# A change to a kernel

A Trainium2 kernel in raw Bass. Each change is traced through the code before it is run; then its result is given, and at the end why.

## The inputs

From the reference program:

~~~python
D_MODEL = 1024
BATCH = 1
SEQ = 512
DEPTH = 2
CTX_LEN = 256
GRID_W = 64
D_MIX = D_MODEL
D_CONV = D_MIX // 2
CONV_WIDTH = 31
H_MLSTM = 4
D_MLSTM = D_MIX - D_CONV
HD_MLSTM = D_MLSTM // H_MLSTM
MLSTM_CHUNK = 64
N_GATES = 4
EVEN_IN = 2 * D_CONV + 4 * D_MLSTM + N_GATES * H_MLSTM
D_POOL = D_MIX // 4
POOL_WINDOWS = (2, 4, 8, 16)
POOL_GROUP = D_POOL // len(POOL_WINDOWS)
HEAD_DIM = 128
N_Q_HEADS = (D_MIX - D_POOL) // HEAD_DIM
N_KV_HEADS = 2
Q_PER_KV = N_Q_HEADS // N_KV_HEADS
D_Q = N_Q_HEADS * HEAD_DIM
D_KV = N_KV_HEADS * HEAD_DIM
ODD_IN = D_POOL + D_Q + 2 * D_KV
Q_BLOCK = 128
ROPE_THETA = 10000.0
D_FF = 256 * ((8 * D_MODEL // 3 + 255) // 256)
FFN_CONV_WIDTH = 3
N_EVEN = (DEPTH + 1) // 2
N_ODD = DEPTH // 2
EPS = 1e-6
ADA_STD = 0.5
kernel_name = 'hybrid_conv_mlstm_pool_gqa_dit_block'
~~~

The reference program's inputs, by name, type and shape:

~~~text
x: float32 [1, 512, 1024]
c: float32 [1, 1024]
ctx: float32 [1, 256, 1024]
c_ctx: float32 [1024]
ada_w: float32 [2, 1024, 6144]
ada_b: float32 [2, 6144]
mix_pre_g: float32 [2, 1024]
mix_post_g: float32 [2, 1024]
ffn_pre_g: float32 [2, 1024]
ffn_post_g: float32 [2, 1024]
ffn_w_in: float32 [2, 1024, 5632]
ffn_conv_w: float32 [2, 3, 2816]
ffn_w_out: float32 [2, 2816, 1024]
even_w_in: float32 [1, 1024, 3088]
even_w_out: float32 [1, 1024, 1024]
conv_dw_w: float32 [1, 31, 512]
conv_ln_g: float32 [1, 512]
conv_ln_b: float32 [1, 512]
mlstm_gate_b: float32 [1, 4, 4]
mlstm_norm_g: float32 [1, 512]
odd_w_in: float32 [1, 1024, 1536]
odd_w_out: float32 [1, 1024, 1024]
pool_w: float32 [1, 4, 64, 64]
pool_scale: float32 [1, 256]
q_norm_g: float32 [1, 128]
k_norm_g: float32 [1, 128]
~~~

## The kernel

This version passes the check below. Parts that the changes do not touch are left out, as marked.

~~~python
from collections import namedtuple
from contextlib import ExitStack
import numpy as np
import concourse.bass as bass
from concourse import mybir
F32 = mybir.dt.float32
F32R = mybir.dt.float32r
ALU = mybir.AluOpType
ACT = mybir.ActivationFunctionType
AX = mybir.AxisListType
P = 128
D = 1024
KD = D // P
LAT = 512
CTX = 256
T = LAT + CTX
NT = T // P
NL = LAT // P
# ... lines 19 to 41 left out
class Steps:
    def __init__(self, eng, sem):
        self.eng, self.sem, self.count, self.reg, self.per, self.first = eng, sem, 0, None, 0, 0
    def done(self, ins):
        self.count += 1
        ins.then_inc(self.sem, 1)
        return self.value()
    def value(self):
        return self.count if self.reg is None else self.reg * self.per + self.count
    def wait(self, value=None):
        self.eng.wait_ge(self.sem, self.value() if value is None else value)
# ... lines 53 to 74 left out
def token_stages():
    stages, tiles, granules, sums, squares, chain = {}, 0, 0, 0, 0, 0
    for name, nt, ktiles in (("out0", NT, KD), ("down00", NT, 8), ("down01", NT, 8), ("down02", NT, 6),
                             ("out1", NL, KD), ("down10", NL, 8), ("down11", NL, 8), ("down12", NL, 6)):
        edge = name in ("out0", "down02", "out1", "down12")
# ... lines 80 to 86 left out
EDGES = ("out0", "down02", "out1", "down12")
# ... lines 88 to 95 left out
BESIDE = {"out0": (2, 0, 8), "down00": (10, 0, 10)}
# ... lines 97 to 116 left out
ITEMS = [("S", 0, q) for q in range(6)]
# ... lines 118 to 121 left out
def build(nc, a, out):
    U, G, N_GRANULES = plan()
    TOK = token_stages()
    ctx = ExitStack()
    with ctx:
# ... lines 127 to 162 left out
        st, yroot, xroot = (small[:, 12 * q:12 * q + 12].rearrange("p (q j) -> p q j", q=2) for q in range(3))
        ysq = small[:, 36:48].rearrange("p (j q) -> p j q", q=2)
        xsq, eps, gate_b, mark = small[:, 48:54], small[:, 54:55], small[:, 55:57], small[:, 57:69]
        ADA = at[0]
# ... lines 167 to 193 left out
        SCR = A0 + 73728
# ... lines 195 to 199 left out
        junk_x = place("junk_x", [P, D], mybir.dt.bfloat16, offset=A0 + 47104)
        junk_0 = place("junk_0", [P, D], offset=H0)
        gates = [place("gates00", [P, 2, D], offset=A0), place("gates01", [P, 2, D], offset=ADA),
# ... lines 203 to 209 left out
        ada_d = place("ada_d", [P, 512], offset=SCR + 8224)
# ... lines 211 to 231 left out
        acc = ctx.enter_context(nc.psum_tensor("acc", [P, 2, 2, 2 * 512], F32))
# ... lines 233 to 247 left out
        tile_full, tile_free, part_used = sem("tile_full"), sem("tile_free"), sem("part_used")
        y_square, y_eps, y_root, y_gated = (sem(n) for n in ("y_square", "y_eps", "y_root", "y_gated"))
        x_new, x_root, x_scale, xn_ready = (sem(n) for n in ("x_new", "x_root", "x_scale", "xn_ready"))
# ... lines 251 to 289 left out
        def stream(j):
            return 0 if j < NL else 1
# ... lines 292 to 297 left out
        def tile_taken(eng, name, a, j):
            t = TOK[name]
            if a and j == t.nt - 1:
                psum_read(eng, U[name])
            else:
                eng.wait_ge(tile_free, t.tiles + a * t.nt + j + 1)
# ... lines 304 to 330 left out
        def _(sp):
# ... lines 332 to 416 left out
            for l in range(2):
                if l:
# ... lines 419 to 433 left out
                    sp.wait_ge(x_new, 2 * NT)
# ... lines 435 to 494 left out
            for j in range(NL):
                sp.wait_ge(x_new, TOK["down12"].chain + j + 1)
                sp.dma_start(out[0, j * P:(j + 1) * P], x[:, j, :]).then_inc(sem("out_done"), 16)
            sp.wait_ge(sem("out_done"), 16 * NL)
        def ada_columns(pe, u, i, c, of):
            pe.wait_ge(ada_used, 4 * c.seq + 8 + 4 * c.per_seq * i)
            for q in range(4):
                for e in range(len(c.vectors)):
                    at_ = 1008 + len(c.vectors) * q + e
                    last = nc.tensor.matmul(acc[:, u % 2, 0, at_:at_ + 1], of[e][:, q * P:(q + 1) * P], ones[:, 0:1],
                                            start=True, stop=True)
            return last
        def beside_columns(pe, name, e):
            pe.wait_ge(ada_used, 4 * (BESIDE[name][0] + e) + 8)
            for q in range(4):
                for x_ in range(2):
                    at_ = 8 * e + 2 * q + x_
                    last = nc.tensor.matmul(bank(1 - U[name] % 2, 1, 0)[:, at_:at_ + 1], sums_of[x_][:, q * P:(q + 1) * P],
                                            ones[:, 0:1], start=True, stop=True)
            last.then_inc(cols_used, 1)
        def product(pe, u, n, rhs, ready, segs=SEGS[T], i=0, ada=None, of=None, halves=(0, 1), amid=None):
            s = u % 2
            psum_free(pe, u, i)
            for part in range(2):
                slot = (n + part) % 4
                pe.wait_ge(low, n + part + 5 + 4 * i)
                for kk in range(4):
                    k = 4 * part + kk
                    ready(k)
                    for m in halves:
                        c = slice(m * P, (m + 1) * P)
                        for q, (w, x_) in enumerate(((w_hi, rhs[0]), (w_hi, rhs[1]), (w_lo, rhs[0]))):
                            for t0, t1 in segs:
                                last = nc.tensor.matmul(acc[:, s, m, t0:t1], w[:, slot, kk, c], x_[:, k, t0:t1],
# ... lines 529 to 531 left out
            if ada:
                last = ada_columns(pe, u, i, ada, of or sums_of)
            last.then_inc(unit_done, 1)
        def first_products(pe, u, n, rhs, segs, ready, between):
            for e, (t0, t1) in enumerate(segs):
                for x in range(2):
# ... lines 538 to 540 left out
                    for part in range(2):
# ... lines 542 to 546 left out
                        for kk in range(4):
                            k = 4 * part + kk
                            for m in range(2):
                                c = slice(m * P, (m + 1) * P)
                                for q, (w, x_) in enumerate(((0, rhs[0]), (0, rhs[1]), (1, rhs[0]))):
                                    last = nc.tensor.matmul(acc[:, s, m, t0:t1], w_of(m_)[w][:, kk, c], x_[:, k, t0:t1],
# ... lines 553 to 556 left out
        def turn(pe, name, j):
            q = TOK[name].chain + j
            pe.wait_ge(xn_ready, NT + q + 1)
            if j >= 2:
                pe.wait_ge(t_ready, KD + q - 1)
                pe.wait_ge(t_other, q - 1)
            for k in range(KD):
                last = nc.tensor.transpose(turned_bank(name, j, k), xn[j % 2][:, k * P:(k + 1) * P], ident[:, :])
            last.then_inc(turned, 1)
        def token_products(pe, name, lhs, ready):
            t, d, n = TOK[name], U[name], G[name]
            nt, half = t.nt, t.half
            def step(a, g, j):
                m_ = n + a * half + g
                for kk in range(2):
                    k = 2 * g + kk
                    for q, (w, x_) in enumerate(((w_hi, lhs[0]), (w_lo, lhs[0]), (w_hi, lhs[1]))):
                        last = nc.tensor.matmul(tile_bank(name, a, j), x_[:, k, j * P:(j + 1) * P],
# ... lines 575 to 578 left out
            for a in range(2):
                if a and t.edge:
                    for j in range(nt):
                        if j >= 2:
                            pe.wait_ge(tile_free, t.tiles + (j - 2 if j < 4 else nt + j - 2) + 1)
                        if j == 1 and name in BESIDE:
                            pe.wait_ge(cols_taken, list(BESIDE).index(name) + 1)
                        for g in range(half):
# ... lines 587 to 593 left out
                            if g == (0 if name[:3] == "out" else half - 1) and name != "down12" and j >= 2:
                                turn(pe, name, j - 2)
                    if name[:3] == "out":
                        turn(pe, name, nt - 2)
                    continue
                for g in range(half):
# ... lines 600 to 602 left out
                    for j in range(nt):
# ... lines 604 to 607 left out
                        if not g and a and j == 1 and name in BESIDE:
                            pe.wait_ge(cols_taken, list(BESIDE).index(name) + 1)
# ... lines 610 to 617 left out
        def _(pe):
# ... lines 619 to 664 left out
            for j in range(4):
                product(pe, U["conv"] + j, G["conv"] + 2 * j, h, always if j else lambda k: pe.wait_ge(h0_ready, k + 1),
                        ada=EVEN[j - 1] if j in (1, 2) else None, of=sums_even[j - 1] if j in (1, 2) else None)
# ... lines 668 to 673 left out
            for x_, row in enumerate((5, 0, 3, 4)):
                for j in range(NT):
                    c = (x_ * NT + j) * 8
# ... lines 677 to 709 left out
            def ada_part(hd, q):
                x_, half = divmod(q, 2)
                c = 944 + 4 * hd + 2 * x_
                if not x_:
                    pe.wait_ge(adam_full[half], 16 * (hd + 1))
                for kk in range(4):
                    last = nc.tensor.matmul(acc[:, 0, 1, c:c + 2], ada_m[:, half, kk, x_ * P:(x_ + 1) * P], cond[:, 4 * half + kk, :],
                                            start=False, stop=(half == 1 and kk == 3), skip_group_check=True)
                if x_:
                    last.then_inc(adam_used, 1)
            pending = None
            for z, (kind, hd, q) in enumerate(ITEMS):
# ... lines 722 to 724 left out
                if z >= 2:
                    was, of, q_ = ITEMS[z - 2]
                    if was == "S":
                        pe.wait_ge(sem("p_ready"), 16 * of + STEPS[q_][-1][0] + 1)
                    else:
                        pe.wait_ge(sem("merged_ready"), of + 1)
# ... lines 731 to 734 left out
                if kind == "S":
                    for t0, t1 in (SEGS[T] if ORDER[q] >= NL else SEGS[LAT]):
# ... lines 737 to 758 left out
            def tile_wait(name, e):
                pe.wait_ge(h_tile, TOK[name].chain + 2 * e + 2)
            def ffn(l, edge, tokens):
                segs, nt = SEGS[tokens], tokens // P
                for g, off, count, chunks in SEGMENTS[l]:
                    if not off:
                        if g:
                            pe.wait_ge(tile_free, TOK[f"down{l}{g - 1}"].tiles + nt + 2)
                        else:
                            first_products(pe, U[f"up{l}0"], G[f"up{l}0"], h, [(256 * e, 256 * e + 256) for e in range(nt // 2)],
                                           lambda e: tile_wait(edge, e), lambda e: None if e else turn(pe, edge, nt - 1))
                            off, count = off + 1, count - 1
                    u, n = U[f"up{l}{g}"] + 2 * off, G[f"up{l}{g}"] + 4 * off
                    if count:
                        with turns(pe, count) as i:
                            for j in range(2):
                                product(pe, u + j, n + 2 * j, h, always, segs=segs, i=i, ada=chunks[j] if chunks else None, of=sums_of[j:])
                    if off + count == FFN_GROUPS[g] // 2:
                        hid0 = sum(FFN_GROUPS[:g]) // 2 + FT // 2 * l
                        token_products(pe, f"down{l}{g}", (hid_hi, hid_lo),
                                       lambda k: pe.wait_ge(sem("hid_ready"), hid0 + k // 2 + 1))
# ... lines 780 to 786 stand in the diff
                    pe.wait_ge(sem("asq_ready"), m + 1)
                    tiles, first = (NL, NL * (m - first_tile)) if m < N_Q else (NT, NT * (m - N_Q))
                    for j in range(tiles):
                        last = nc.tensor.matmul(to[:, first + j:first + j + 1], asq[:, m % 2, j * P:(j + 1) * P],
                                                ones[:, 0:1], start=True, stop=True)
                    last.then_inc(sem("asq_used"), 1)
            def rotated(v, s_):
                pe.wait_ge(sem("rotw_ready"), 2)
                for m in range(2):
                    x_ = inb[:, 2 + 2 * v + m, :] if v < 3 else kT[:, m, 0:LAT]
                    last = nc.tensor.matmul(bank(s_, m, 1), rotw[:, 1 + v // 3, :], x_, start=True, stop=True)
                last.then_inc(sem("rot_full"), 1)
            def heads_01():
                q = TOK["down02"].chain + NT
# ... lines 801 to 816 left out
            tile_wait("down02", 2)
# ... lines 818 to 855 left out
            def scores(n):
                hd, i = divmod(n, NL)
# ... lines 858 to 865 left out
            for n in range(N_Q * NL):
                hd, i = divmod(n, NL)
# ... lines 868 to 873 left out
                if n + 2 < N_Q * NL:
# ... lines 875 to 882 left out
                if n < N_Q * NL - 1:
# ... lines 884 to 888 left out
        def _(act):
# ... lines 890 to 910 left out
            def x_squares(j, q, dst):
                if q:
                    act.wait_ge(sem("x_square"), q)
                nc.scalar.activation(dst, x[:, j, :], ACT.Square, scale=1.0 / 32, accum_out=xsq[:, j:j + 1]
                                     ).then_inc(sem("x_square"), 1)
                act.wait_ge(sem("x_square"), q + 1)
                nc.scalar.activation(xroot[:, 0, j:j + 1], xsq[:, j:j + 1], ACT.Sqrt, bias=eps[:, 0:1]).then_inc(x_root, 1)
            def tile_half(name, j, l, comp):
                q = TOK[name].chain + j
                s_ = stream(j)
                act.wait_ge(turned, q + 1)
                if j >= 2:
                    act.wait_ge(h_tile, q - 1)
                for k in range(4, KD):
                    last = nc.scalar.activation(tb[j % 2][:, k, :], turned_bank(name, j, k), ACT.Identity,
                                                bias=mods[:, l, comp, k, s_:s_ + 1], scale=mods[:, l, comp + 1, k, s_:s_ + 1])
                last.then_inc(t_other, 1)
            def tile_high(name, j):
                act.wait_ge(t_ready, KD + TOK[name].chain + j + 1)
                act.wait_ge(t_other, TOK[name].chain + j + 1)
                nc.scalar.activation(h_hi[:, :, j * P:(j + 1) * P], tb[j % 2][:, :, :], ACT.Copy).then_inc(t_high, 1)
            def y_squares(name, a, j):
                t = TOK[name]
# ... lines 934 to 936 left out
                else:
                    tile_taken(act, name, a, j)
                    src = y[:, j, 512 * a:512 * a + 512]
                q = t.squares + a * t.nt + j
                if q:
                    act.wait_ge(y_square, q)
                nc.scalar.activation(junk[:, :], src, ACT.Square, scale=1.0 / 32, accum_out=ysq[:, j, a:a + 1]
                                     ).then_inc(y_square, 1)
            def token_part(name, a):
                t, n = TOK[name], G[name]
                for g in range(t.half):
                    granule_used(act, name, a * t.half + g)
                    take_high(n + a * t.half + g + 4)
            def edge(name, l, comp):
                t, n = TOK[name], G[name]
                nt, half, on = t.nt, t.half, name != "down12"
                behind = 1 if name[:3] == "out" else 2
                for g in range(half - 1):
                    granule_used(act, name, g)
                    take_high(n + g + 4)
                for j in range(nt):
                    y_squares(name, 0, j)
                granule_used(act, name, half - 1)
# ... lines 960 to 965 stand in the diff
                        for g in range(1, half - 1):
                            granule_used(act, name, half + g)
                            take_high(n + half + g + 4)
                    y_squares(name, 1, j)
                    q = t.chain + j
                    act.wait_ge(y_square, t.squares + nt + j + 1)
                    nc.scalar.activation(yroot[:, 0, j:j + 1], ysq[:, j, 1:2], ACT.Sqrt, bias=ysq[:, j, 0:1]).then_inc(y_root, 1)
                    if not on:
# ... lines 974 to 986 stand in the diff
            tile_rows = [0] * 5
            def vector_rows(block_, src):
                r = tile_rows[block_]
                n = src.shape[0]
                act.dma_start(vrows[r:r + n, block_, :], src).then_inc(sem("vec_in"), 16)
                tile_rows[block_] = r + n
            gains = ("mix_pre_g", "mix_post_g", "ffn_pre_g", "ffn_post_g")
            for l in range(2):
                vector_rows(l, a["ada_b"][l].rearrange("(r p) -> r p", p=P))
                for g in gains:
# ... lines 997 to 1009 left out
            for j in range(NT):
                act.wait_ge(x_in[j], 16)
                x_squares(j, j, junk_0[:, :])
# ... lines 1013 to 1068 left out
            sa.done(nc.scalar.activation(rows[0:8, 1, :], rows[0:8, 0, :], ACT.Abs))
            sa.wait()
            sa.done(nc.scalar.activation(rows[0:8, 1, :], rows[0:8, 1, :], ACT.Exp, scale=-1.0))
            sa.wait()
# ... lines 1073 to 1102 left out
            def conv_root():
                act.wait_ge(sem("ln_var"), 1)
                for t0, t1 in SEGS[T]:
                    last = nc.scalar.activation(ln_root[:, t0:t1], acc[:, 1, 1, t0:t1], ACT.Sqrt, scale=1.0 / 512, bias=eps[:, 0:1])
                last.then_inc(sem("ln_rooted"), 1)
            def conv_silu():
                for t in range(4):
# ... lines 1110 to 1113 left out
                    sa.done(last)
            def conv_high(t):
                sa.wait()
# ... lines 1117 to 1119 left out
            def finish(hd):
# ... lines 1121 to 1127 left out
                nc.scalar.activation(hss[:, 1, :], hss[:, 1, :], ACT.Sqrt).then_inc(sem("hss_root"), 1)
# ... lines 1129 to 1162 left out
            def ffn(l, tokens):
# ... lines 1164 to 1166 left out
                for g, off, count, chunks in SEGMENTS[l]:
# ... lines 1168 to 1192 left out
                    if off + count < FFN_GROUPS[g] // 2:
                        continue
                    name = f"down{l}{g}"
                    if g == len(FFN_GROUPS) - 1:
                        edge(name, 1, 0)
# ... lines 1198 to 1200 left out
            edge("out0", 0, 3)
# ... lines 1202 to 1230 left out
            nc.scalar.activation(acol[:, :], acol[:, :], ACT.Sqrt).then_inc(root, 1)
# ... lines 1232 to 1239 left out
            def head_high(hd):
                if hd < N_Q - 1:
                    act.wait_ge(sem("pv_done"), NL * (hd + 1))
# ... lines 1243 to 1246 left out
            for n in range(N_Q * NL):
                hd, i_ = divmod(n, NL)
# ... lines 1249 to 1260 left out
            edge("out1", 1, 3)
            ffn(1, LAT)
        @block.vector
        def _(dve):
            sd = Steps(dve, sem("dve_step"))
            mods_flat = mods[:, :, :, :, :].rearrange("p l c k s -> p l (c k) s")
            def vt(out_, in0, in1, op):
                return nc.vector.tensor_tensor(out_, in0, in1, op)
            def ada_sums(c, of, i=0):
# ... lines 1270 to 1272 left out
                for k in range(KD):
                    if k % 2 == 0:
                        dve.wait_ge(ada_full[k // 2], 16 * (seq + 1) + 16 * c.per_seq * i)
                    for e, x_ in enumerate(c.vectors):
                        w, scale = ada_w[:, k // 2, k % 2, :], cond[:, k, x_:x_ + 1]
                        if not k:
                            ins = nc.vector.tensor_scalar(of[e], w, scale, None, ALU.mult)
                        else:
                            if k % 2 == 0:
                                dve.wait_ge(ada_used, used(k - 1))
                            else:
                                sd.wait(sd.value() - (nv - 1))
                            ins = nc.vector.scalar_tensor_tensor(of[e], w, scale, of[e], ALU.mult, ALU.add)
                        if k % 2 and e == nv - 1:
                            ins.then_inc(ada_used, 1)
                        else:
                            sd.done(ins)
            def take_low(n, i=0):
                if n < N_GRANULES:
                    dve.wait_ge(high, n + 1 + 4 * i)
                    hi, lo = w_of(n)
                    vt(lo, raw[:, n % 2], hi.bitcast(F32), ALU.subtract).then_inc(low, 1)
            def unit_low(n, i=0):
                take_low(n, i)
                take_low(n + 1, i)
            def gain_scale(l, comp, col, streams=2):
                for s in range(streams):
                    last = nc.vector.scalar_tensor_tensor(mods[:, l, comp, :, s], mods[:, l, comp, :, s], 1.0,
                                                          (vec1 if l else vec0)[:, col:col + KD], ALU.add, ALU.mult)
                return last
            def gain_gate(l, comp, col, streams=2):
                for s in range(streams):
                    last = vt(mods[:, l, comp, :, s], mods[:, l, comp, :, s], (vec1 if l else vec0)[:, col:col + KD], ALU.mult)
                return last
            def x_normed(j, q):
                dve.wait_ge(x_root, q + 1)
                sd.done(nc.vector.reciprocal(xroot[:, 1, j:j + 1], xroot[:, 0, j:j + 1]))
                sd.wait()
                nc.vector.tensor_scalar(xn[j % 2][:, :], x[:, j, :], xroot[:, 1, j:j + 1], None, ALU.mult).then_inc(xn_ready, 1)
            def tile_half(name, j, l, comp):
                q = TOK[name].chain + j
                s_ = stream(j)
                dve.wait_ge(turned, q + 1)
                if j >= 2:
                    dve.wait_ge(h_tile, q - 1)
                for k in range(4):
                    last = nc.vector.tensor_scalar(tb[j % 2][:, k, :], turned_bank(name, j, k), mods[:, l, comp + 1, k, s_:s_ + 1],
                                                   mods[:, l, comp, k, s_:s_ + 1], ALU.mult, ALU.add)
                last.then_inc(t_ready, 1)
            def tile_low(name, j):
                dve.wait_ge(t_high, KD + TOK[name].chain + j + 1)
                c = slice(j * P, (j + 1) * P)
                vt(h_lo[:, :, c], tb[j % 2][:, :, :], h_hi[:, :, c].bitcast(F32), ALU.subtract).then_inc(h_tile, 1)
            def summed(name, g, a, j):
                t = TOK[name]
                if name[:3] == "out":
                    dve.wait_ge(y_square, t.squares + a * t.nt + j + 1)
# ... lines 1330 to 1332 left out
                if name[:3] == "out":
                    ins = vt(dst, src, gates[2 * int(name[3])][:, stream(j), 512 * a:512 * a + 512], ALU.mult)
                elif g:
                    ins = vt(dst, src, dst, ALU.add)
                else:
                    ins = nc.vector.tensor_copy(dst, src)
                if a and j == t.nt - 1:
                    ins.then_inc(set_free[U[name] % 2], 1)
                else:
                    ins.then_inc(tile_free, 1)
            def first_half(name, g):
                t, n = TOK[name], G[name]
                if name in BESIDE:
                    seq, l, cols = BESIDE[name]
                    of = list(BESIDE).index(name)
                for m in range(t.half - 1):
                    if name in BESIDE and m % 2 == 0:
                        if m:
                            dve.wait_ge(cols_used, 2 * of + 1)
                        ada_sums(Chunk((0, 1), seq + m // 2, 0, 0, 0), sums_of)
                    take_low(n + m + 4)
                if name in BESIDE:
                    dve.wait_ge(cols_used, 2 * of + 2)
                    k = slice(4 * cols, 4 * cols + 8)
                    vt(mods_flat[:, l, k, :], bank(1 - U[name] % 2, 1, 0)[:, 0:16].rearrange("p (t s) -> p t s", s=2),
                       (vec1 if l else vec0)[:, k].unsqueeze(2).to_broadcast([P, 8, 2]), ALU.add).then_inc(cols_taken, 1)
                    dve.wait_ge(cols_taken, of + 1)
# ... lines 1360 to 1363 left out
            def token_part(name, g, a):
                t, n = TOK[name], G[name]
                if a:
                    for m in range(t.half - 1):
                        take_low(n + t.half + m + 4)
# ... lines 1369 to 1372 left out
                take_low(n + a * t.half + t.half + 3)
            def edge(name, l, comp, rows_in):
                t, n = TOK[name], G[name]
                nt, half, on, mixer = t.nt, t.half, name != "down12", name[:3] == "out"
                idx = EDGES.index(name)
                def normed(j):
                    q = t.chain + j
                    dve.wait_ge(x_new, q + 1)
                    if j >= 2:
                        dve.wait_ge(turned, q - 1)
                    x_normed(j, NT + q)
                first_half(name, 2)
                dve.wait_ge(gates_in, rows_in)
                for j in range(nt):
                    summed(name, 2, 0, j)
                take_low(n + half + 3)
                if on:
                    take_low(n + half + 4)
                dve.wait_ge(y_square, t.squares + nt)
                nc.vector.tensor_scalar(ysq[:, 0:nt, 0], ysq[:, 0:nt, 0], EPS, None, ALU.add).then_inc(y_eps, 1)
# ... lines 1393 to 1434 stand in the diff
            nc.vector.memset(ones[:, :], 1.0).then_inc(sem("ones_set"), 1)
            nc.vector.memset(eps[:, :], EPS).then_inc(sem("eps_set"), 1)
            nc.vector.memset(mark[:, 0:1], 0.0).then_inc(set_free[0], 1)
            nc.vector.memset(mark[:, 1:2], 0.0).then_inc(set_free[1], 1)
            nc.vector.memset(mark[:, 11:12], 0.0).then_inc(sem("ffn_conv"), 1)
            def turned_token(j):
                u = U["xt"]
                if j < NT - 1:
                    dve.wait_ge(xt_full, j + 1)
                else:
                    psum_full(dve, u)
# ... lines 1446 to 1459 left out
            for p in range(4):
# ... lines 1461 to 1465 left out
                sums = acc[:, u % 2, p // 2, 512 * (p % 2):512 * (p % 2) + 8].rearrange("p (c q s) -> p c q s", c=2, q=2)
                bias = vec0[:, 0:16].rearrange("p (c k) -> p c k", c=2)[:, :, k].unsqueeze(3).to_broadcast([P, 2, 2, 2])
                ins = vt(mods[:, 0, 0:2, k, :], sums, bias, ALU.add)
                if p == 3:
                    ins.then_inc(set_free[u % 2], 1)
                    psum_read(dve, u)
                else:
                    sd.done(ins)
                    sd.wait()
                sd.done(nc.vector.scalar_tensor_tensor(mods[:, 0, 1, k, :], mods[:, 0, 1, k, :], 1.0,
                                                       vec0[:, 48 + 2 * p:50 + 2 * p].unsqueeze(2).to_broadcast([P, 2, 2]),
                                                       ALU.add, ALU.mult))
                sd.wait()
                for kk in (2 * p, 2 * p + 1):
                    for s, (t0, t1) in enumerate(SEGS[T]):
                        last = nc.vector.tensor_scalar(xT[:, kk, t0:t1], xT[:, kk, t0:t1], mods[:, 0, 1, kk, s:s + 1],
                                                       mods[:, 0, 0, kk, s:s + 1], ALU.mult, ALU.add)
# ... lines 1483 to 1487 left out
            def gate_inputs(first):
                for t in (first, first + 1):
                    for (t0, t1), c in zip(SEGS[T], (U_LAT, U_CTX)):
                        last = vt(conv_u[:, t + 1, c:c + t1 - t0], conv_u[:, t + 1, c:c + t1 - t0], sig_b[:, t, t0:t1], ALU.mult)
                last.then_inc(sem("sig_used"), 1)
            def conv_tile(t, lows):
                dve.wait_ge(sem("sig_used"), t // 2 + 1)
                dst = conv_u[:, t, HALF:HALF + taps_len]
                for w in range(TAPS):
                    src = conv_u[:, t + 1, w:w + taps_len]
                    sd.wait()
                    tap = dw_w[:, w, t:t + 1]
                    if w == 0:
                        ins = nc.vector.tensor_scalar(dst, src, tap, None, ALU.mult)
                    else:
                        ins = nc.vector.scalar_tensor_tensor(dst, src, tap, dst, ALU.mult, ALU.add)
                    sd.done(ins)
                    if w in lows:
                        unit_low(lows[w])
                sd.wait()
# ... lines 1508 to 1519 left out
            sd.done(nc.vector.scalar_tensor_tensor(r8[0], r8[0], 0.0, r8[1], ALU.min, ALU.subtract))
            sd.wait()
            def scan(dst, src, op, other):
                sd.done(nc.vector.tensor_tensor_scan(dst[0][:, con], src[0][:, con], src[0][:, con], 0.0, op, other))
                back = sd.done(nc.vector.tensor_tensor_scan(dst[1][:, ::-1], src[1][:, ::-1], src[1][:, ::-1], 0.0, op, other))
                sd.wait(back)
                sd.done(nc.vector.tensor_tensor_scan(dst[0][:, lat], src[0][:, lat], src[0][:, lat],
                                                     dst[0][:, T - 1:T], op, other))
                sd.wait()
            scan((r8[3], r8[4]), (r8[0], r8[0]), ALU.add, ALU.bypass)
            b_i = gate_b[0:8, 1:2]
            sd.done(nc.vector.scalar_tensor_tensor(r8[5], r8[2], b_i, r8[3], ALU.add, ALU.subtract))
            sd.done(nc.vector.scalar_tensor_tensor(r8[0], r8[2], b_i, r8[4], ALU.add, ALU.subtract))
            sd.wait()
            scan((r8[1], r8[2]), (r8[5], r8[0]), ALU.max, ALU.bypass)
            sd.done(vt(r8[3], r8[3], r8[1], ALU.add))
            sd.done(vt(r8[4], r8[4], r8[2], ALU.add))
            sd.wait()
# ... lines 1538 to 1542 left out
            nc.vector.tensor_copy(mark[:, 2:3], ident[:, 0:1]).then_inc(sem("conv_done"), 1)
            conv_segs = tuple(zip(SEGS[T], (HALF, U_CTX)))
            dve.wait_ge(sem("ln_mean"), 1)
            for t in range(4):
                for (t0, t1), c in conv_segs:
                    x_ = conv_u[:, t, c:c + t1 - t0]
                    last = nc.vector.scalar_tensor_tensor(x_, acc[:, 1, 0, t0:t1], -1.0 / 512, x_, ALU.mult, ALU.add)
                last.then_inc(sem("conv_centred"), 1)
            def conv_inverse(c):
                dve.wait_ge(sem("ln_rooted"), 1)
                sd.done(nc.vector.reciprocal(ln_root[:, c:c + 256], ln_root[:, c:c + 256]))
            def conv_normed(t):
                sd.wait()
                dve.wait_ge(sem("ln_sq_ready"), 4)
                for (t0, t1), c in conv_segs:
                    x_ = conv_u[:, t, c:c + t1 - t0]
                    last = vt(x_, x_, ln_root[:, t0:t1], ALU.mult)
                last.then_inc(sem("conv_normed"), 1)
            def conv_low(t):
                dve.wait_ge(sem("conv_high"), t + 1)
                for (t0, t1), c in conv_segs:
                    last = vt(h_lo[:, t, t0:t1], conv_u[:, t, c:c + t1 - t0], h_hi[:, t, t0:t1].bitcast(F32), ALU.subtract)
                last.then_inc(sem("conv_low"), 1)
            def head_low(hd):
                dve.wait_ge(sem("mix_high"), hd + 1)
                vt(h_lo[:, 4 + hd, :], merged[:, :], h_hi[:, 4 + hd, :].bitcast(F32), ALU.subtract).then_inc(h_ready, 1)
            scale = float(HD) ** -0.5
            masked = 0
            for z, (kind, hd, q) in enumerate(ITEMS):
# ... lines 1572 to 1575 left out
                if kind == "X":
# ... lines 1577 to 1582 left out
                    continue
# ... lines 1584 to 1606 left out
                if q == 5:
                    dve.wait_ge(sem("den_abs"), hd + 1)
                    for d in range(2):
                        sd.done(vt(den[:, 1].rearrange("p b c -> p (b c)")[:, 6 * d:6 * d + 6],
                                   den[:, 0].rearrange("p b c -> p (b c)")[:, 6 * d:6 * d + 6],
                                   gcols[:, 2 + d, :, hd + 4 * d], ALU.max))
                    sd.wait()
                    sd.done(nc.vector.reciprocal(den[:, 1], den[:, 1]))
                    sd.wait()
                    w_ = den[:, 1].rearrange("p b c -> p (b c)")
                    def sums(d, t):
# ... lines 1618 to 1624 left out
                    sd.done(vt(h_tok[:, :, :].rearrange("p (b c) t -> p b c t", b=2), forward,
                               w_[:, 0:NT].rearrange("p (b c) -> p b c", b=2).unsqueeze(3).to_broadcast([P, 2, 3, HD]), ALU.mult))
                    sd.wait()
                    for t in range(NT):
                        last = nc.vector.scalar_tensor_tensor(h_tok[:, t, :], sums(1, t), w_[:, 6 + t:7 + t], h_tok[:, t, :],
                                                              ALU.mult, ALU.add)
                    last.then_inc(sem("sums_read"), 1)
                    if hd < HEADS - 1:
                        continue
                if (q == 0 and hd) or q == 5:
                    of = hd if q == 5 else hd - 1
                    dve.wait_ge(sem("hss_ready"), of + 1)
                    sd.done(nc.vector.tensor_scalar(hss[:, 1, :], hss[:, 0, :], 1.0 / HD, EPS, ALU.mult, ALU.add))
                    sd.wait()
                    nc.vector.reciprocal(hss[:, 1, :], hss[:, 1, :]).then_inc(sem("hss_recip"), 1)
                    dve.wait_ge(sem("hss_root"), of + 1)
                    vt(h_tok[:, :, :], h_tok[:, :, :], hss[:, 1, :].unsqueeze(2).to_broadcast([P, NT, P]), ALU.mult
# ... lines 1642 to 1645 left out
            vt(mods_flat[:, 0, 24:32, :], acc[:, 0, 1, 944:960].rearrange("p (t s) -> p t s", s=2),
               vec0[:, 24:32].unsqueeze(2).to_broadcast([P, 8, 2]), ALU.add)
            gain_gate(0, 2, 56).then_inc(gates_set, 1)
            nc.vector.tensor_copy(mark[:, 3:4], ident[:, 0:1]).then_inc(set_free[0], 1)
            nc.vector.tensor_copy(mark[:, 4:5], ident[:, 0:1]).then_inc(set_free[1], 1)
            def ffn(l, tokens):
# ... lines 1652 to 1655 left out
                for g, off, count, chunks in SEGMENTS[l]:
                    tile, pair = sum(FFN_GROUPS[:g]) + 2 * off, FT // 2 * l + sum(FFN_GROUPS[:g]) // 2 + off
                    with turns(dve, count) as i:
# ... lines 1659 to 1664 left out
                        if n in early:
                            take_low(n + 4)
                        psum_read(dve, u, i)
                        for w in range(3):
                            for m in range(2):
                                c = ffn_cw[:, l, bass.ds(2 * i + (w * FT + tile + m), 1)]
                                if w:
                                    sd.wait(sd.value() - 1)
                                for (t0, t1), c0 in segs:
                                    src = gpad[:, m, c0 - 1 + w:c0 - 1 + w + t1 - t0]
                                    dst = hid[:, bass.ds(2 * i + (2 * off + m), 1), t0:t1]
                                    if w:
                                        ins = nc.vector.scalar_tensor_tensor(dst, src, c, dst, ALU.mult, ALU.add)
                                    else:
                                        ins = nc.vector.tensor_scalar(dst, src, c, None, ALU.mult)
                                if w == 2 and m:
                                    ins.then_inc(sem("ffn_conv"), 1)
                                else:
                                    sd.done(ins)
                        if n not in early:
                            take_low(n + 4, i)
                        take_low(n + 5, i)
# ... lines 1687 to 1693 left out
                        vt(hid_, hid_, acc[:, u % 2, :, 0:tokens], ALU.mult).then_inc(set_free[u % 2], 1)
                        dve.wait_ge(sem("hid_high"), pair + 1 + i)
                        vt(hid_lo[:, k, 0:tokens], hid_, hid_hi[:, k, 0:tokens].bitcast(F32), ALU.subtract
# ... lines 1697 to 1707 left out
            edge("out0", 0, 3, 32)
            ffn(0, T)
            edge("down02", 1, 0, 64)
            n, own, other = G["in1"], U["in1"] % 2, 1 - U["in1"] % 2
            dve.wait_ge(h_tile, 2 * NT)
            sd.done(nc.vector.memset(pu[:, :, :], 0.0))
            sd.wait()
            psum_read(dve, U["in1"])
            sd.done(nc.vector.tensor_copy(pu[:, :, 8:8 + LAT], inb[:, 0:2, :]))
            unit_low(n + 4)
            sd.wait()
            sd.done(vt(ps2[:, :, 1:PW], pu[:, :, 0:PW - 1], pu[:, :, 1:PW], ALU.add))
            sd.wait()
            sd.done(vt(ps4[:, :, 2:PW - 1], ps2[:, :, 1:PW - 2], ps2[:, :, 3:PW], ALU.add))
            unit_low(n + 6)
            c8 = slice(8, 8 + LAT)
            def head_means(pairs, src, cols):
                dve.wait_ge(sem("asq_used"), 2 * pairs)
                nc.vector.tensor_scalar(acol[:, cols], src[:, 0:cols.stop - cols.start], 1.0 / HD, EPS, ALU.mult, ALU.add
                                        ).then_inc(sem("sums_taken"), 1)
            def rotary(v, s_, m):
                dve.wait_ge(sem("rot_full"), v + 1)
                if not m and v:
                    sd.wait()
                x_ = inb[:, 2 + 2 * v + m, :] if v < 3 else kT[:, m, 0:LAT]
                g = vec1[:, 82 + v // 3:83 + v // 3]
                ins = vt(rt1[:, m, :], bank(s_, m, 1), rope[:, 1, :], ALU.mult)
                sd.done(nc.vector.scalar_tensor_tensor(x_, x_, g, rope[:, 0, :], ALU.mult, ALU.mult))
                if m:
                    ins.then_inc(sem("rot_taken"), 1)
                    dve.wait_ge(sem("rot_taken"), v + 1)
                else:
                    ins.then_inc(sem("rot_half"), 1)
                    dve.wait_ge(sem("rot_half"), v + 1)
                sd.wait()
                sd.done(vt(x_, x_, rt1[:, m, :], ALU.add))
# ... lines 1744 to 1748 left out
            sd.wait()
            sd.done(vt(ps2[0:64, 0, c8], ps2[0:64, 0, c8], icnt[0:64, 0, :], ALU.mult))
            sd.done(vt(ps2[64:128, 0, c8], ps4[64:128, 0, c8], icnt[64:128, 0, :], ALU.mult))
            sd.done(vt(ps2[:, 1, 4:PW - 3], ps4[:, 1, 2:PW - 5], ps4[:, 1, 6:PW - 1], ALU.add))
# ... lines 1753 to 1756 left out
            sd.wait()
            sd.done(vt(ps4[:, 1, c8], ps2[:, 1, 4:4 + LAT], ps2[:, 1, 12:12 + LAT], ALU.add))
            sd.wait()
            sd.done(vt(ps4[64:128, 1, c8], ps4[64:128, 1, c8], icnt[64:128, 1, :], ALU.mult))
            sd.done(vt(ps4[0:64, 1, c8], ps2[0:64, 1, c8], icnt[0:64, 1, :], ALU.mult))
            sd.wait()
            vt(pu[:, 0, c8], ps2[:, 0, c8], pu[:, 0, c8], ALU.subtract)
            vt(pu[:, 1, c8], ps4[:, 1, c8], pu[:, 1, c8], ALU.subtract).then_inc(sem("pooled"), 1)
# ... lines 1765 to 1771 left out
            head_means(4, bank(other, 1, 1), slice(NL * N_Q, 36))
            dve.wait_ge(sem("sums_taken"), 4)
            nc.vector.reciprocal(acol[:, :], acol[:, :]).then_inc(recip, 1)
            rotary(3, own, 0)
            dve.wait_ge(root, 1)
            for m in range(2):
                c = NL * N_Q + NT * m
                vt(adiag[:, m, :].rearrange("p (j t) -> p j t", t=P), ident[:, :].unsqueeze(1).to_broadcast([P, NT, P]),
# ... lines 1780 to 1782 left out
            sd.done(nc.vector.tensor_scalar(kT[:, :, LAT:T], kT[:, :, LAT:T], vec1[:, 83:84], None, ALU.mult))
            sd.done(nc.vector.tensor_scalar(acol[:, 0:NL * N_Q], acol[:, 0:NL * N_Q], scale, None, ALU.mult))
            unit_low(n + 12)
            sd.wait()
            dve.wait_ge(sem("kb_full"), 1)
            nc.vector.tensor_tensor(kT[:, :, :], kT[:, :, :], acc[:, own, :, 0:T], ALU.mult).then_inc(sem("qk_ready"), 1)
            def head_low(hd):
                dve.wait_ge(sem("o_high"), hd + 1)
                c = (hd % 2) * 512
                vt(h_lo[:, 2 + hd, 0:LAT], acc[:, 1, 1, c:c + 512], h_hi[:, 2 + hd, 0:LAT].bitcast(F32), ALU.subtract
                   ).then_inc(h_ready, 1)
            for n in range(N_Q * NL + 1):
                if n < N_Q * NL:
                    dve.wait_ge(sem("score_full"), n + 1)
                    sd.done(nc.vector.reduce_max(arow[:, n, 0:1], acc[:, 0, n % 2, 0:T], AX.X))
                    sd.wait()
# ... lines 1799 to 1802 left out
                elif n == 3:
                    dve.wait_ge(sem("pool_high"), 1)
                    vt(h_lo[:, 0:2, 0:LAT], ps2[:, :, 0:LAT], h_hi[:, 0:2, 0:LAT].bitcast(F32), ALU.subtract).then_inc(h_ready, 2)
# ... lines 1806 to 1810 left out
                if n < N_Q * NL:
                    dve.wait_ge(sem("score_exp"), n + 1)
                    sd.done(nc.vector.reciprocal(arow[:, n, 3:4], arow[:, n, 2:3]))
                    sd.wait()
                    nc.vector.tensor_scalar(ptile[:, n % 2, :], ptile[:, n % 2, :], arow[:, n, 3:4], None, ALU.mult
                                            ).then_inc(sem("pn_ready"), 1)
                    if n % NL == 2 and n > NL:
                        head_low(n // NL - 1)
            head_low(N_Q - 1)
            dve.wait_ge(h_ready, HEADS + KD)
            nc.vector.tensor_copy(mark[:, 7:8], ident[:, 0:1]).then_inc(set_free[0], 1)
            nc.vector.tensor_copy(mark[:, 8:9], ident[:, 0:1]).then_inc(set_free[1], 1)
            edge("out1", 1, 3, 80)
            ffn(1, LAT)
            edge("down12", 1, 0, 96)
        @block.gpsimd
        def _(pool):
            nc.gpsimd.memset(mark[:, 9:10], 0.0).then_inc(low, 4)
            nc.gpsimd.memset(mark[:, 10:11], 0.0).then_inc(ada_used, 4)
# ... lines 1830 to 1833 left out
            nc.gpsimd.memset(conv_u[:, :, :], 0.0).then_inc(sem("conv_zero"), 1)
            pool.wait_ge(unit_done, U["turned"] + 1)
            pool.wait_ge(sem("m_out"), 32)
            nc.gpsimd.memset(v_tok[:, :, :, HD:VW], 1.0).then_inc(sem("v_ones"), 1)
            for kind, hd, q in ITEMS:
                if kind == "S":
                    s_tile = ORDER[q]
                    for e, (d, t0, t1) in STEPS[q]:
                        if t0 <= s_tile * P < t1:
                            pool.wait_ge(sem("e_ready"), 16 * hd + e + 1)
                            block_ = probs[e % 4][:, s_tile * P - t0:s_tile * P - t0 + P]
# ... lines 1845 to 1858 stand in the diff
def constants():
    freq = HD // 4
    inv = (10000.0 ** (-np.arange(freq, dtype=np.float32) / np.float32(freq))).astype(np.float32)
    t = np.arange(LAT)
    row, col = (t // 64).astype(np.float32), (t % 64).astype(np.float32)
    angle = np.concatenate([row[:, None] * inv, col[:, None] * inv], axis=-1).astype(np.float32)
    of_pair = np.arange(HD) // 2
    rope = np.stack([np.cos(angle)[:, of_pair].T, np.sin(angle)[:, of_pair].T]).astype(np.float32)
    rotate = np.zeros((P, P), np.float32)
    even = np.arange(0, P, 2)
    rotate[even + 1, even] = -1.0
# ... lines 1870 to 1888 left out
~~~

## The check

Each version is built for the chip and then run in the instruction-level simulator with its race detector on. The run must end, and the outputs must be finite and agree with the reference within bounds. A version can fail by a data race, a semaphore race, a deadlock, NaN or inf, wrong values, a read of memory that it has not written, or a refusal by the build. The simulator fills memory that was never written with NaN and refuses most reads of bytes that still belong to an earlier tile. The race detector takes semaphore waits and drains, with what follows from them, as order. Queue order serves between TensorE's matmuls and transposes, except in the row-tile case below; on another engine it does not order a compute instruction's write after an earlier compute instruction's read, whatever the distance. It also counts as data races, when nothing orders them, two engines on one PSUM bank and 32-partition quadrant, reads included; two matmuls from different row tiles of one tiling mode into one bank and quadrant; and two Pool instructions in which different Q7 cores both read or both write the same 16 partitions, the cores being counted from each operand's start partition. A wait on an engine's compute instruction covers its earlier compute instructions. Most reads of SBUF or PSUM bytes last written under another tensor's name are refused, padding included.

## Change 1, to the kernel above

~~~diff
--- before.py
+++ after.py
@@ -780,7 +780,7 @@
             token_products(pe, "out0", h, lambda k: pe.wait_ge(sem("conv_low") if k < 4 else h_ready, k % 4 + 1))
             ffn(0, "out0", T)
             first_products(pe, U["in1"], G["in1"], h, [(0, 256), (256, 512)], lambda e: tile_wait("down02", e),
-                           lambda e: turn(pe, "down02", NT - 2 + e) if e < 2 else None)
+                           lambda e: [turn(pe, "down02", j) for j in (NT - 2, NT - 1)] if e == 2 else None)
             own, other = U["in1"] % 2, 1 - U["in1"] % 2
             def head_sums(first_tile, end_tile, to):
                 for m in range(first_tile, end_tile):
@@ -960,6 +960,7 @@
                 take_high(n + half + 3)
                 if on:
                     take_high(n + half + 4)
+                nc.scalar.activation(mark[:, 10:11], eps[:, 0:1], ACT.Sqrt)
                 act.wait_ge(y_eps, EDGES.index(name) + 1)
                 for j in range(nt):
                     if j == nt - 1 and on:
@@ -974,13 +975,18 @@
                         continue
                     if j >= behind:
                         tile_half(name, j - behind, l, comp)
-                    act.wait_ge(x_new, q + 1)
-                    x_squares(j, NT + q, junk_x[:, :])
+                    if name != "down02" or j < NL:
+                        act.wait_ge(x_new, q + 1)
+                        x_squares(j, NT + q, junk_x[:, :])
                     if j >= behind:
                         tile_high(name, j - behind)
                 if on:
                     granule_used(act, name, 2 * half - 1)
                     take_high(n + 2 * half + 3)
+                    if name == "down02":
+                        for j in range(NL, NT):
+                            act.wait_ge(x_new, t.chain + j + 1)
+                            x_squares(j, NT + t.chain + j, junk_x[:, :])
                     for j in range(nt - behind, nt):
                         tile_half(name, j, l, comp)
                         tile_high(name, j)
@@ -1393,42 +1399,57 @@
                 if not mixer:
                     for j in range(nt):
                         vt(y[:, j, 0:512], y[:, j, 0:512], gates[idx][:, stream(j), 0:512], ALU.mult)
+                def added(j):
+                    q = t.chain + j
+                    if not mixer:
+                        sd.done(vt(ada_d[:, :], y[:, j, 512:1024], gates[idx][:, stream(j), 512:1024], ALU.mult))
+                    dve.wait_ge(y_root, q + 1)
+                    sd.done(nc.vector.reciprocal(yroot[:, 1, j:j + 1], yroot[:, 0, j:j + 1]))
+                    sd.wait()
+                    if mixer:
+                        nc.vector.scalar_tensor_tensor(x[:, j, :], y[:, j, :], yroot[:, 1, j:j + 1], x[:, j, :], ALU.mult, ALU.add
+                                                       ).then_inc(x_new, 1)
+                        return
+                    for half_, of in ((0, y[:, j, 0:512]), (1, ada_d[:, :])):
+                        x_ = x[:, j, 512 * half_:512 * half_ + 512]
+                        ins = nc.vector.scalar_tensor_tensor(x_, of, yroot[:, 1, j:j + 1], x_, ALU.mult, ALU.add)
+                    ins.then_inc(x_new, 1)
                 for j in range(nt):
                     if j == nt - 1 and on:
                         for m in range(1, half - 1):
                             take_low(n + half + m + 4)
                     summed(name, 2, 1, j)
-                    if on and not mixer:
+                    if not on:
+                        added(j)
+                        continue
+                    if mixer:
+                        added(j)
                         if j:
-                            normed(j - 1)
-                        if j >= 3:
-                            tile_low(name, j - 3)
-                    q = t.chain + j
-                    dve.wait_ge(y_root, q + 1)
-                    sd.done(nc.vector.reciprocal(yroot[:, 1, j:j + 1], yroot[:, 0, j:j + 1]))
-                    if not mixer:
-                        dve.wait_ge(y_gated, t.sums // 2 + j + 1)
-                    sd.wait()
-                    nc.vector.scalar_tensor_tensor(x[:, j, :], y[:, j, :], yroot[:, 1, j:j + 1], x[:, j, :], ALU.mult, ALU.add
-                                                   ).then_inc(x_new, 1)
-                    if not on:
+                            tile_half(name, j - 1, l, comp)
+                        normed(j)
+                        if j:
+                            tile_low(name, j - 1)
                         continue
-                    if not mixer:
-                        if j >= 2:
-                            tile_half(name, j - 2, l, comp)
-                        continue
-                    if j:
-                        tile_half(name, j - 1, l, comp)
-                    normed(j)
-                    if j:
-                        tile_low(name, j - 1)
+                    if 1 <= j <= NL:
+                        normed(j - 1)
+                    if j >= 3:
+                        tile_low(name, j - 3)
+                    if j < NL:
+                        added(j)
+                    if j >= 2:
+                        tile_half(name, j - 2, l, comp)
                 if not on:
                     return
                 if not mixer:
+                    tile_low(name, NL - 1)
+                    take_low(n + 2 * half + 3)
+                    for j in range(NL, nt):
+                        added(j)
                     nc.vector.memset(poolw[:, :, :], 0.0).then_inc(sem("poolw_zero"), 1)
-                    normed(nt - 1)
-                    tile_low(name, nt - 3)
-                take_low(n + 2 * half + 3)
+                    for j in range(NL, nt):
+                        normed(j)
+                else:
+                    take_low(n + 2 * half + 3)
                 for j in range(nt - (1 if mixer else 2), nt):
                     tile_half(name, j, l, comp)
                     tile_low(name, j)
@@ -1845,14 +1866,6 @@
                             sign = -1 if d else 1
                             nc.gpsimd.affine_select(out=block_, in_=block_, compare_op=ALU.is_ge, fill=0.0, base=0,
                                                     pattern=[[sign, P]], channel_multiplier=-sign).then_inc(sem("e_masked"), 1)
-            def edge(name):
-                t = TOK[name]
-                for j in range(t.nt):
-                    pool.wait_ge(y_square, t.squares + t.nt + j + 1)
-                    nc.gpsimd.tensor_tensor(y[:, j, 512:1024], y[:, j, 512:1024],
-                                            gates[EDGES.index(name)][:, stream(j), 512:1024], ALU.mult).then_inc(y_gated, 1)
-            edge("down02")
-            edge("down12")
 _INS = ("x", "c", "ctx", "c_ctx", "ada_w", "ada_b", "mix_pre_g", "mix_post_g", "ffn_pre_g", "ffn_post_g", "ffn_w_in",
         "ffn_conv_w", "ffn_w_out", "even_w_in", "even_w_out", "conv_dw_w", "conv_ln_g", "conv_ln_b", "mlstm_gate_b",
         "mlstm_norm_g", "odd_w_in", "odd_w_out", "pool_w", "pool_scale", "q_norm_g", "k_norm_g")
~~~

### Trace

1. The hunks in order.
 - PE, `first_products` for `in1`: `turn("down02", 4)` and `turn("down02", 5)` both move to callback index 2.
 - ACT `edge`: a dummy Sqrt of `eps` is written to `mark[:, 10:11]` before the `y_eps` wait.
 - ACT `edge`, `down02` only: the `x_new` wait and `x_squares` of tiles 4 and 5 move behind `take_high(n + 2 * half + 3)`.
 - DVE `edge`: a new `added(j)` carries the gate multiply and the residual add. For non-mixer edges `ada_d` ([P, 512]) receives `y[:, j, 512:1024] * gates`, and two `scalar_tensor_tensor` halves update `x`. In `down02`, `added(4)` and `added(5)` run after the loop, followed by `normed(4)` and `normed(5)`.
 - Pool: both `edge` calls go, and with them the `y_square` wait, the gate multiply in place on `y`, and the `y_gated` increments.

2. PE turns. Does index 2 ever occur? The old callback had the guard `if e < 2 else None`, and the loops are two segments by two `x`, which fits indices 0 to 3; the calling line is left out. `turn(4)` waits for `xn_ready` of tile 4 and for `t_ready` and `t_other` of tile 2. `turn(5)` needs those of tile 3. DVE runs `tile_half` 3 in its trip j = 5, and ACT does the same, so neither wait depends on a later PE turn. The body of `turned_bank` is left out, so its banks cannot be named here; the printed evidence gives no conflict.

3. Could the move hang PE against DVE? Index 1 needs the fourth `in1` granule low. `down02` has half = 3, so lows run to n+8 inside the loop, and `take_low(n + 2 * half + 3)`, which is n+9, now stands before `added(4)`. It needs ACT's `take_high` for n+9, which now stands before `x_squares(4)`. ACT waits there for granule use by PE in `down02`. `tile_low(3)` on DVE needs `tile_high(3)`, given by ACT in trip j = 5. No cycle appears.

4. ACT `x_squares`. Tile 4 uses q = NT + chain + 4 and waits for `x_square` at that value; tiles 0 to 3 have already brought it there. The order of increments is unchanged, and `normed(4)` waits `x_root` at q + 1, which only that tile's root supplies.

5. The dummy Sqrt. `eps` is set early and already serves as a bias. Pool's memset of `mark[:, 10:11]` posts `ada_used`, on which DVE waits within its ada sums, long before `out0`. No printed engine reads that column. Successive edges are separated by ACT's own `y_square` waits, so the repeated write has order.

6. Removed Pool work. Without it, `y[:, j, 512:1024]` stays ungated, which suits `added`, since the product goes to `ada_d`. Arithmetic agrees: `x += yroot * (y * gate)` in both halves, with `y[:, j, 0:512]` gated earlier in place. What also disappeared is the path `summed` → ACT `y_square` → Pool → `y_gated` → DVE, which ordered the gate product, then on Pool, and DVE's read of it after `summed`.

7. Does anything now order `vt(ada_d[:, :], y[:, j, 512:1024], ...)` after `summed`? Take `down02`, j = 0. `summed(name, 2, 1, 0)` runs `vt(dst, src, dst, ALU.add)` into `y` and posts `tile_free`. The branch for `normed` is off at j = 0, and the next DVE instruction is the `vt` that reads those bytes. `dve.wait_ge(y_root, q + 1)`, which would bring the ACT chain behind `tile_free`, comes after it. The Trainium skill's VectorE page says that the DRAIN does not make a same-engine read-after-write safe without a semaphore. The address line of `dst` is left out, but ACT reads the second half from `y[:, j, 512 * a:512 * a + 512]` after the same signal, so the bytes are these. For j = 1 to 3, `normed(j - 1)` posts a `sd` step after `summed(j)` and waits on it, which does cover that read.

8. `ada_d` between trips: is the read in one trip ordered before the write in the next? Inside a trip, the `sd.wait()` after the reciprocal covers the write before the read. From `added(0)` to `added(3)`, `normed(j - 1)` waits `x_new` at chain + j, which is the last reader's own increment. That closes them.

9. From `added(4)` to `added(5)` nothing stands between. The last instruction of `added(4)` is the half reading `ada_d[:, :]` with `ins.then_inc(x_new, 1)`. The first of `added(5)` is `sd.done(vt(ada_d[:, :], y[:, 5, 512:1024], ...))`. The `y_root` wait and `sd.wait()` follow the write, and no wait on `x_new` precedes it. On VectorE, queue order does not order a write after an earlier read, at any distance, so these are unordered accesses to the same 512 columns.

10. `down12` takes `if not on: added(j); continue`. Between `added(0)` and `added(1)` only `summed(name, 2, 1, 1)` runs, and its printed lines have no wait on `x_new` or on a step after the read. PE's `tile_free` waits for tiles 2 and 3 name first-half counts, earlier than that read. The same write-after-read gap recurs, and so does the read of freshly summed `y`.

11. Other users of `ada_d`. Its earlier readers cannot be named from the print, since the line that makes `sums_of` is left out; PE sums before `down02` precede the products whose tiles DVE awaits. Whether other names lie on those bytes is left out; the new code writes all of `ada_d` before reading it.

12. Ranking: the earliest fault is the `y` read at `down02` j = 0, backed by the `ada_d` overwrite from tile 4 to tile 5, which no printed or hidden line can separate since both bodies are shown whole. Values may well come out right in timing, but the race detector is on. The forecast is a data race on VectorE.

Verdict before the run: it fails with a data race (chance of passing: 4 in 100).

### Result

The version failed with a data race.

~~~text
RaceCondition: Single-core race (core 0)
READ(y_87) without proper synchronization with prior op WRITE(y_87) which is DVE instruction #954, but this READ is only synchronized with DVE instructions through #944.
Prior Instruction I-11711 : DVE TensorTensor wait:S[tile_full]>=40 out=[dt.float32@y_87_set+512:[[6144, 128], [1, 512]]] in=[dt.float32@acc_set+2048:[[4096, 128], [1, 512]], dt.float32@y_87_set+512:[[6144, 128], [1, 512]]] op=AluOpType.add  update:S[tile_free]++1
Current Instruction I-11712 : DVE TensorTensor out=[dt.float32@ada_d_107_set:[[512, 128], [1, 512]]] in=[dt.float32@y_87_set+512:[[6144, 128], [1, 512]], dt.float32@gates01_98_set+512:[[2048, 128], [1, 512]]] op=AluOpType.mult  update:S[dve_step]++1
~~~

## Trying a fix

Step 7 found it: WRITE(y_87), #954, is `summed(name, 2, 1, 0)`; the READ is the product into `ada_d`, covered only through #944. Moving the `y_root` wait ahead supplies the order. Steps 9 and 10's overwrite of `ada_d` needs `x_new` at q as well.

~~~diff
--- before.py
+++ after.py
@@ -1402,7 +1402,8 @@
                 def added(j):
                     q = t.chain + j
+                    dve.wait_ge(y_root, q + 1)
                     if not mixer:
+                        dve.wait_ge(x_new, q)
                         sd.done(vt(ada_d[:, :], y[:, j, 512:1024], gates[idx][:, stream(j), 512:1024], ALU.mult))
-                    dve.wait_ge(y_root, q + 1)
                     sd.done(nc.vector.reciprocal(yroot[:, 1, j:j + 1], yroot[:, 0, j:j + 1]))
                     sd.wait()
~~~

`y_root` at q + 1 follows ACT's square of tile j, which waited for `summed`, so the product is ordered behind it. `x_new` at q is the previous tile's last read of `ada_d`, already issued, so neither wait can close a cycle. The remaining risk is in left-out lines: tensors placed over `ada_d` or `poolw`, and the banks of the two moved turns. No printed line shows a conflict there, so a pass is likelier than not. Chance of passing: 77 in 100.

The patched version passed the check.

The run confirms that both waits suffice in the simulator; the patched version was not run on a chip. The patch cures the `y` read and the `ada_d` overwrite, in `down12` too. It orders more than needed: the product now waits for ACT's Square and Sqrt of the tile, where the sum's own increment would do. The try was wrong that step 10's overwrite needs `x_new` as well. In `down12`, `summed(name, 2, 1, j)` comes after `added(j - 1)` on VectorE, so the `y_root` wait, which follows that sum through ACT, also covers the earlier read of `ada_d`. Only `added(5)` of `down02` needs the `x_new` wait, since `summed` of tile 5 comes before `added(4)`. The forecast's no-cycle reason covers only `x_new`; `y_root` was already awaited one instruction later.

## Why change 1 failed

The rule is the one that step 7 takes from the VectorE page: queue order and the DRAIN after each instruction do not make a VectorE read after a VectorE write safe. The race detector wants a semaphore wait or a drain that orders the two. In the older kernel Pool did the multiply after `y_square`, and DVE read the product only after `y_root` and `y_gated`.

That page measured a stale tail of about 32 bf16 columns when the next op read the tail of a tile just written. The pair here is adjacent too, but it reads all 512 columns from the first one, a case that page does not measure; whether a chip would return stale values here is not shown, since this kernel was not run on one.

The trace in hindsight. The forecast was right, and step 7 decided it, naming the very pair in the message.

Step 5 holds: the patched version keeps the dummy write to `mark[:, 10:11]` and passed.

Step 9's and step 10's `ada_d` overwrite is not in the message, and no run tested it alone. For tile 5 of `down02` the patched version closes it with `dve.wait_ge(x_new, q)`. That value is chain + 5, which is `added(4)`'s increment. In `down12` the earlier `y_root` wait closes it already.

Steps 2 and 11 rested partly on left-out lines; the pass shows no conflict there. Step 3's lack of a cycle fits the passing run, which keeps the change's order on PE and ACT.

To carry over. When work moves from another engine onto VectorE, list the semaphore waits that went with it, and check that some wait or explicit drain, its own or an earlier one, orders each moved instruction after the VectorE write it reads and after the last reader of any scratch buffer it rewrites.
